# A change to a kernel

A Trainium2 kernel in raw Bass. Each change is traced through the code before it is run; then its result is given, and at the end why.

## The inputs

From the reference program:

~~~python
D_MODEL = 1024
BATCH = 1
SEQ = 256
DEPTH = 1
N_HEADS = 8
HEAD_DIM = 128
ATTN_WIDTH = N_HEADS * HEAD_DIM
ROPE_THETA = 10000.0
IDX_HEADS = 8
IDX_DIM = 64
IDX_TOPK_MAX = 256
Q_BLOCK = 32
SGU_GROUPS = 8
SGU_WIDTH = 1024
SGU_GROUP_DIM = SGU_WIDTH // SGU_GROUPS
CHUNK = 128
N_GROUPS = 4
EXPERTS_PER_GROUP = 8
N_EXPERTS = N_GROUPS * EXPERTS_PER_GROUP
TOP_K_INNER = 2
D_EXPERT = 256
NORM_EPS = 1e-6
SPLIT_SIZES = (ATTN_WIDTH, ATTN_WIDTH, ATTN_WIDTH,
               IDX_HEADS * IDX_DIM, IDX_DIM, IDX_HEADS,
               SGU_WIDTH, SGU_WIDTH,
               D_MODEL, D_MODEL)
D_IN_PROJ = sum(SPLIT_SIZES)
HEAD_DIM_2 = 64
A_HEADS = 4
B_HEADS = 4
C_HEADS = 8
C_KV_HEADS = 2
A_W = A_HEADS * HEAD_DIM_2
B_W = B_HEADS * HEAD_DIM_2
C_QW = C_HEADS * HEAD_DIM_2
C_KVW = C_KV_HEADS * HEAD_DIM_2
N_BRANCH = 3
IN_SIZES = (A_W, A_W, A_W, B_W, B_W, B_W, B_HEADS, C_QW, C_KVW, C_KVW, D_MODEL, D_MODEL, D_MODEL)
IN_COLS = sum(IN_SIZES)
MOBA_BLOCK = 256
def setup_inputs(seed=0):
    out = dict(first_inputs(seed))
    for name, value in second_inputs(seed + 1).items():
        if name != "x":
            out[name + "_2"] = value
    return out
def setup_inputs(seed=0):
    import zlib
    import numpy as np
    out = dict(_drawn_inputs(seed))
    spreads = {}
    factors = {'sgu_norm_g': 2.796,
     'b_router_group': 4.862,
     'b_router_expert': 3.831,
     'ln1_2': 2.712,
     'sinks_2': 5.041,
     'conv_b_2': 3.824,
     'ln2_2': 3.273}
    for name, (base, spread) in spreads.items():
        noise = np.random.default_rng([zlib.crc32(name.encode()), seed]).standard_normal(out[name].shape)
        drawn = base * np.exp(spread * noise) if base else spread * noise
        out[name] = __import__('jax').numpy.asarray(drawn.astype(out[name].dtype))
    for name, factor in factors.items():
        out[name] = (out[name] * factor).astype(out[name].dtype)
    return out
~~~

## The kernel

This version passes the check below. Parts that the changes do not touch are left out, as marked.

~~~python
import numpy as np
import concourse.bass as bass
from concourse import mybir
from contextlib import ExitStack
P = 128
S = 256
NT = S // P
D = 1024
KT = D // P
HEADS = 8
IDX_HEADS = 8
IDX_DIM = 64
# ... lines 13 to 15 left out
EXPERTS = 32
FE = 256
BANK = 512
UNIT = 512
STAGES = 2
QUAD = 4
TOPK_ROUNDS = SELECT // 8
POOL_SPLITS = (("pc", 0), ("wo2", 0))
CAP = P // QUAD
QUADS = EXPERTS // QUAD
# ... lines 26 to 64 left out
def schedule():
# ... lines 66 to 184 left out
    for n, u in enumerate(units):
# ... lines 186 to 189 left out
        u["size"] = {"kiwi": KT * P, "kvc": KT * 260}.get(u["name"], KT * UNIT)
# ... lines 191 to 195 left out
def two_blocks(nc, a, out):
# ... lines 197 to 202 left out
    with ctx:
        def sb(name, shape, dt=fp32):
            return ctx.enter_context(nc.sbuf_tensor(name, shape, dt))
        def sem(name):
            return ctx.enter_context(nc.semaphore(name))
# ... lines 208 to 214 left out
        stage = at_kib("stage", 0, [P, STAGES, KT * UNIT])
        w_hi = at_kib("w_hi", 32, [P, STAGES, KT * UNIT], r32)
        w_lo = at_kib("w_lo", 64, [P, STAGES, KT * UNIT], r32)
        moe_ring = at_kib("moe_ring", 0, [P, 3, 2 * KT * UNIT])
        up_odd = at_kib("up_odd", 136, [P, 2, KT // 2, UNIT])
        up_odd_c = at_kib("up_odd_c", 96, [P, KT // 2, UNIT])
        up_odd_d = at_kib("up_odd_d", 152, [P, KT // 2, UNIT])
        down_odd_a = at_kib("down_odd_a", 176, [P, 2, 2, D])
        down_odd_b = at_kib("down_odd_b", 104, [P, 2, 2, D])
        h_tok = at_kib("h_tok", 96, [P, NT, D])
# ... lines 225 to 232 left out
        v_tok = at_kib("v_tok", 136, [P, NT, D])
# ... lines 234 to 236 left out
        sv = at_kib("sv", 152, [P, NT * D])
        sv_tok = sv[:, :].rearrange("p (t d) -> p t d", t=NT)
        gate_sv = sv[:, :].rearrange("p (f t) -> p f t", t=S)
        down_hi = at_kib("down_hi", 152, [P, 2 * D], r32)
        gate_ga = at_kib("gate_ga", 160, [P, KT, S])
        sgu_bias = gate_ga[:, 4:8, :].rearrange("p f t -> p (f t)")
        down_lo = at_kib("down_lo", 160, [P, 2 * D], r32)
        down_hi9 = at_kib("down_hi9", 0, [P, 2 * D], r32)
        down_lo9 = at_kib("down_lo9", 8, [P, 2 * D], r32)
        y_tok = at_kib("y_tok", 104, [P, NT, D])
        y_junk = at_kib("y_junk", 112, [P, NT, D])
# ... lines 248 to 250 left out
        wide_g = at_kib("wide_g", 160, [P, D])
        choice = at_kib("choice", 192, [P, NT, D])
        router_rows = at_kib("router_rows", 164, [P, S])
        mreg = at_kib("mreg", 168, [P, NT * D])
# ... lines 255 to 257 left out
        rope_a = mreg[:, 0:2 * BANK].rearrange("p (b n) -> p b n", b=2)
        rope_b = mreg[:, 2 * BANK:4 * BANK].rearrange("p (b n) -> p b n", b=2)
# ... lines 260 to 264 left out
        sgu_raw = oreg[:, 0:D].rearrange("p (g s) -> p g s", g=8)
        sgu_wt = oreg[:, D:2 * D].rearrange("p (g t) -> p g t", g=8)
# ... lines 267 to 269 left out
        stage_b = at_kib("stage_b", 176, [P, KT * UNIT])
# ... lines 271 to 281 left out
        forget = [v_tok[:, 0, 640:D], v_tok[:, 1, 640:D], qk[:, 13 * S:13 * S + 384], qk[:, 13 * S + 384:16 * S]]
# ... lines 283 to 296 left out
        ss, ms, rstd, nwt, half_neg, ss_g, rstd2 = [cell(NT) for _ in range(7)]
        freq, sinks, b_f = cell(2), cell(8), cell(4)
        nmax, sums, rinv, esink = cell(4), cell(4), cell(4), cell(4)
        m8 = cell(16)
        sgu_mv, sgu_st = cell(4), cell(24)
        logf, lf2, cum = cell(8), cell(8), cell(8)
        npass_i = cell(1).bitcast(i32)
        rows_a, rows_b = qk[:, 0:P], qk[0:88, P:2 * P]
        rel_lhs, bucket = qk[0:34, 2 * P:2 * P + 12], qk[0:34, 512:512 + SKEW]
        rel_row = qk[0:12, 1024:1024 + SKEW]
        pos_i = k_feat[:, 0, :].bitcast(i32)
        ang, turns = k_feat[:, 1:3, :], k_feat[:, 3:5, :]
        lg = choice[:, 0, 0:72].rearrange("p (t e) -> p t e", t=NT)
        g_cell = [choice[:, 0, 128 + 16 * n:136 + 16 * n].rearrange("p (t g) -> p t g", t=NT) for n in range(8)]
        e_cell = [choice[:, 1, 64 * n:64 * n + 64].rearrange("p (t e) -> p t e", t=NT) for n in range(10)]
        one_cell = [choice[:, 0, 320 + 2 * n:322 + 2 * n] for n in range(16)]
        pick = qk[:, 0:256].rearrange("p (t e c) -> p t e c", t=NT, e=QUAD)
        pick_gate = qk[:, 256:512].rearrange("p (t e c) -> p t e c", t=NT, e=QUAD)
        spread = qk[:, 512:768]
        xg = qk[:, 768:1792].rearrange("p (k c) -> p k c", k=KT)
        silu_g, act_tok = qk[:, 1792:2048], qk[:, 2048:2304]
        act_feat = qk[:, 2304:2560].rearrange("p (f c) -> p f c", f=2)
        y_slots = qk[:, 2560:3584]
        conv = qk[:, 0:2048].rearrange("p (b m t) -> p b m t", b=2, m=4)
        silu_ff = qk[:, 2048:3072].rearrange("p (b n) -> p b n", b=2)
        ps = ctx.enter_context(nc.psum_tensor("ps", [P, 8, BANK], fp32))
        bias_rows = nc.dram_tensor("bias_rows", [12, COPIES, SKEW], fp32).ap()
        loaded = [sem(f"loaded{n}") for n in range(STAGES)]
        hi_ready, lo_ready, pool_lo_ready = sem("hi_ready"), sem("lo_ready"), sem("pool_lo_ready")
        act_split, dve_split = sem("act_split"), sem("dve_split")
        router_in, router_done = sem("router_in"), sem("router_done")
        router_zero, rows_ready = sem("router_zero"), sem("rows_ready")
        gain_in, vec_in, tab_in, misc_in, pos_in = sem("gain_in"), sem("vec_in"), sem("tab_in"), sem("misc_in"), sem("pos_in")
        x_in = [sem(f"x_in{n}") for n in range(NT)]
        bias_out, bias_in, normf_in, lnf_in, out_done = sem("bias_out"), sem("bias_in"), sem("normf_in"), sem("lnf_in"), sem("out_done")
        pj_full, at_full = sem("pj_full"), sem("at_full")
        pj_free = [sem(f"pj_free{n}") for n in range(4)]
        at_free = [sem(f"at_free{n}") for n in range(4)]
        dve_done, act_done, pool_done = sem("dve_done"), sem("act_done"), sem("pool_done")
        consts_ready = sem("consts_ready")
        vec_ready = sem("vec_ready")
        relrow_ready = sem("relrow_ready")
        squares, pow_ready, xs_ready, norm_tr = sem("squares"), sem("pow_ready"), sem("xs_ready"), sem("norm_tr")
        xf_act, xf_dve = sem("xf_act"), sem("xf_dve")
        ang_ready, trig_ready = sem("ang_ready"), sem("trig_ready")
        rope_parts, rope_added = sem("rope_parts"), sem("rope_added")
        score_added, score_ready = sem("score_added"), sem("score_ready")
        causal_ready, picked, mask_ready = sem("causal_ready"), sem("picked"), sem("mask_ready")
        sgu_var, sgu_pow, sgu_normed = sem("sgu_var"), sem("sgu_pow"), sem("sgu_normed")
        sguw_masked, mixed = sem("sguw_masked"), sem("mixed")
        lmax_ready, exp_done, rinv_ready = sem("lmax_ready"), sem("exp_done"), sem("rinv_ready")
        p_normed, av_hi = sem("p_normed"), sem("av_hi")
        gated, pab_added, merged_ready, h_ready = sem("gated"), sem("pab_added"), sem("merged_ready"), sem("h_ready")
# ... lines 350 to 355 stand in the diff
        silu_ready, act_ready, act_tr, actf_ready = sem("silu_ready"), sem("act_ready"), sem("act_tr"), sem("actf_ready")
        down_a, down_b, y_a, y_b, scattered = sem("down_a"), sem("down_b"), sem("y_a"), sem("y_b"), sem("scattered")
        scaled, squares_g, ms_ready, rstd_ready = sem("scaled"), sem("squares_g"), sem("ms_ready"), sem("rstd_ready")
        logf_ready, exp_f, ln_f, forget_ready, cum_ready = sem("logf_ready"), sem("exp_f"), sem("ln_f"), sem("forget_ready"), sem("cum_ready")
        esink_ready = sem("esink_ready")
        ff_up_in, ff_down_in = [sem(f"ff_up_in{n}") for n in range(2)], [sem(f"ff_down_in{n}") for n in range(2)]
        ff_hi, ff_lo, ffd_hi, ffd_lo = sem("ff_hi"), sem("ff_lo"), sem("ffd_hi"), sem("ffd_lo")
        ff_act_hi, ff_act_lo = sem("ff_act_hi"), sem("ff_act_lo")
        ff_up, ff_tap, ff_half, ff_conv, ff_silu, ff_act, ff_down = sem("ff_up"), sem("ff_tap"), sem("ff_half"), sem("ff_conv"), sem("ff_silu"), sem("ff_act"), sem("ff_down")
        ff_down0 = sem("ff_down0")
        y_ready = [sem(f"y_ready{n}") for n in range(NT)]
        block = ctx.enter_context(nc.Block())
        class Chain:
            def __init__(self, eng, done):
                self.eng, self.done, self.n = eng, done, 0
            def step(self, ins):
                self.n += 1
                ins.then_inc(self.done, 1)
                self.eng.wait_ge(self.done, self.n)
        def pj_wait_free(eng, n):
            if n >= 4:
                eng.wait_ge(pj_free[n % 4], n // 4)
        def at_wait_free(eng, n):
            if n >= 4:
                eng.wait_ge(at_free[n % 4], n // 4)
        def wait_read(eng, op, kind, i):
            n = where[kind, i]
            for b in range(4):
                if n >= b:
                    eng.wait_ge((pj_free if op == "pj" else at_free)[b], (n - b) // 4 + 1)
        def norm_bank(i, b):
            at = next(n for n, s in enumerate(steps) if s["op"] == "norm" and s["i"] == i)
            after = next(s for s in steps[at:] if s["op"] in ("pj", "ffn"))
            return (after.get("n", 0) + b) % 4
        def wait_split(eng, n, half=1):
            done = [s for s in steps if s["op"] == "split" and (s["unit"], s["half"]) <= (n, half)]
            pool = sum(s["pool"] for s in done)
            first = 2 if n > 0 else half + 1
            eng.wait_ge(lo_ready, first + len(done) - pool)
            if pool:
                eng.wait_ge(pool_lo_ready, pool)
        def col(tensor, base, u):
            if isinstance(u, int):
                return tensor[:, base + 2 * u:base + 2 * u + 1]
            return tensor[:, bass.ds(u * 2 + base, 1)]
        def staged(n):
            return stage[:, units[n]["stage"], :]
        def staged3(n, cols=UNIT):
            return staged(n)[:, 0:KT * cols].rearrange("p (k c) -> p k c", c=cols)
        def parts(n, cols=UNIT):
            return [w[:, n % STAGES, 0:KT * UNIT // cols * cols].rearrange("p (k c) -> p k c", c=cols) for w in (w_hi, w_lo)]
        def ff_stage(p):
            return stage_b[:, :] if p == 0 else stage[:, 0, :]
        def ff_down_pair(u):
            if not isinstance(u, int) or u < FFN_UNITS - 2:
                return down_hi[:, :], down_lo[:, :]
            if u == FFN_UNITS - 2:
                return down_hi9[:, :], down_lo9[:, :]
            return w_hi[:, 0, 0:2 * D], w_lo[:, 0, 0:2 * D]
        def ff_down_stage(p):
            return stage[:, 1, 2 * D * p:2 * D * (p + 1)]
        def head2(h):
            if h < HEADS_A:
                return "a", h // 2, 2 + h // 2, h % 2, h * HD2, h
            if h < HEADS_A + HEADS_B:
                b = h - HEADS_A
                return "b", 4 + b // 2, 6 + b // 2, b % 2, 256 + b * HD2, b
            c = h - HEADS_A - HEADS_B
# ... lines 424 to 434 stand in the diff
        def out2(h):
            kind, qt, _, half, _, _ = head2(h)
            return slice(half * HD2, half * HD2 + HD2), {"a": qt, "b": qt - 2, "c": qt - 4}[kind]
        @block.sync
        def _(eng):
            w_in = a["w_in"][0].rearrange("(k p) n -> p k n", p=P)
            w_in2 = a["w_in_2"][0].rearrange("(k p) n -> p k n", p=P)
            wa = a["w_branch_a"][0].rearrange("(k p) n -> p k n", p=P)
            wb = a["w_branch_b"][0].rearrange("(k p) n -> p k n", p=P)
            wo = a["w_out"][0].rearrange("(k p) n -> p k n", p=P)
            wo2 = a["w_o_2"][0].rearrange("(k p) n -> p k n", p=P)
            first = {"qi": QI0, "q": Q0, "k": K0, "v": V0, "su": SU0, "sv": SV0, "ga": GA0, "gb": GB0}
            def load(n):
                u = units[n]
                name, i, full = u["name"], u["i"], loaded[u["stage"]]
                if name == "kiwi":
                    eng.dma_start(staged3(n, P), w_in[:, :, KI0:KI0 + P]).then_inc(full, 16)
                elif name in first:
                    c = first[name] + i * UNIT
                    eng.dma_start(staged3(n), w_in[:, :, c:c + UNIT]).then_inc(full, 16)
                elif name in ("wa", "wb", "wo", "wo2"):
                    w = {"wa": wa, "wb": wb, "wo": wo, "wo2": wo2}[name]
                    eng.dma_start(staged3(n), w[:, :, i * UNIT:(i + 1) * UNIT]).then_inc(full, 16)
                elif name == "kvc":
                    dst = staged3(n, 260)
                    eng.dma_start(dst[:, :, 0:256], w_in2[:, :, KC0:KC0 + 256]).then_inc(full, 16)
                    eng.dma_start(dst[:, :, 256:260], w_in2[:, :, FB0:FB0 + 4]).then_inc(full, 16)
                elif name in ("qka", "vaqb", "kbvb"):
                    c = {"qka": 0, "vaqb": 512, "kbvb": 1024}[name]
                    eng.dma_start(staged3(n), w_in2[:, :, c:c + UNIT]).then_inc(full, 16)
                elif name == "qc":
                    dst = staged(n).rearrange("p (k i j c) -> p k i j c", k=KT, j=2, c=HD2)
                    src = w_in2[:, :, QC0:QC0 + UNIT].rearrange("p k (j i c) -> p k j i c", j=2, c=HD2)
                    for j in range(2):
                        for k in range(KT):
                            eng.dma_start(dst[:, k, :, j, :], src[:, k, j, :, :]).then_inc(full, 16)
                elif name == "g2":
                    c = GATE0 + i * UNIT
                    eng.dma_start(staged3(n), w_in2[:, :, c:c + UNIT]).then_inc(full, 16)
                elif name == "pab":
                    dst = staged(n).rearrange("p (k c) -> p k c", c=D)
                    eng.dma_start(dst[:, 0:2, :], a["w_pa_2"][0].rearrange("(k p) n -> p k n", p=P)).then_inc(full, 16)
                    eng.dma_start(dst[:, 2:4, :], a["w_pb_2"][0].rearrange("(k p) n -> p k n", p=P)).then_inc(full, 16)
                elif name == "pc":
                    dst = staged(n).rearrange("p (k c) -> p k c", c=D)
                    src = a["w_pc_2"][0].rearrange("(j k p) n -> j p k n", j=2, p=HD2)
                    for j in range(2):
                        eng.dma_start(dst[j * HD2:(j + 1) * HD2, :, :], src[j]).then_inc(full, 16)
            x_view = a["x"][0].rearrange("(t p) d -> p t d", p=P)
            for t in range(NT):
                eng.dma_start(h_tok[:, t, :], x_view[:, t, :]).then_inc(x_in[t], 16)
            eng.dma_start(rows_a[0:8], a["norm1_g"][0].rearrange("(f p) -> f p", p=P)).then_inc(gain_in, 16)
            def small_loads():
                rows = [(rows_a[8:16], a["sgu_norm_g"][0]), (rows_a[24:32], a["ln1_2"][0]),
                        (rows_a[32:40], a["ln2_2"][0]), (rows_a[40:84], a["conv_b_2"][0]), (rows_a[84:128], a["conv_w_2"][0, 0])]
                for dst, src in rows:
                    eng.dma_start(dst, src.rearrange("(f p) -> f p", p=P)).then_inc(vec_in, 16)
                for s in range(2):
                    eng.dma_start(rows_a[16 + 4 * s:20 + 4 * s], a["norm2_g"][0, s * BANK:(s + 1) * BANK].rearrange("(p k) -> k p", k=4),
                                  allow_slow_non_contiguous=True).then_inc(vec_in, 16)
                eng.dma_start(rows_b, a["conv_w_2"][0, 1:3].rearrange("w (f p) -> (w f) p", p=P)).then_inc(vec_in, 16)
                eng.dma_start(rel_lhs[0:32], a["rel_bias_2"]).then_inc(tab_in, 16)
                eng.dma_start(rel_lhs[32:34], a["c_masked"]).then_inc(tab_in, 16)
                eng.dma_start(bucket, a["c_bucket"]).then_inc(tab_in, 16)
                eng.dma_start(sgu_raw, a["sgu_w"][0].rearrange("g t s -> t g s")).then_inc(misc_in, 16)
                eng.dma_start(sgu_bias, a["sgu_b"][0].rearrange("g t -> (g t)").unsqueeze(0).broadcast_to([P, D])).then_inc(misc_in, 16)
                eng.dma_start(b_router[:, 0:GROUPS], a["b_router_group"].broadcast_to([P, GROUPS])).then_inc(misc_in, 16)
                eng.dma_start(b_router[:, GROUPS:], a["b_router_expert"].broadcast_to([P, EXPERTS])).then_inc(misc_in, 16)
                eng.dma_start(b_f, a["b_f_2"].broadcast_to([P, HEADS_B])).then_inc(misc_in, 16)
                eng.dma_start(sinks, a["sinks_2"].broadcast_to([P, HEADS_C])).then_inc(misc_in, 16)
# ... lines 505 to 531 stand in the diff
                if n >= STAGES:
                    wait_split(eng, n - STAGES)
                load(n)
                if n == units_one - 2:
                    eng.wait_ge(pj_full, where["wa", 3] + 1)
                    load_up(1, 1, 0, low)
                    load_down(1, 1, low)
            assert units_one % STAGES == 0 and STAGES == 2
            wait_split(eng, units_one - 2)
            load_up(0, 0, 0, low)
            eng.wait_ge(merged_ready, 4)
            eng.wait_ge(router_zero, 1)
            for s in range(2):
                k = slice(4 * s, 4 * s + 4)
                eng.dma_start(w_router[:, k, 0:GROUPS],
                              a["w_router_group"][0].rearrange("(s p k) n -> s p k n", s=2, p=P)[s]).then_inc(router_in, 16)
                eng.dma_start(w_router[:, k, GROUPS:GROUPS + EXPERTS],
                              a["w_router_expert"][0].rearrange("(s p k) n -> s p k n", s=2, p=P)[s]).then_inc(router_in, 16)
            wait_split(eng, units_one - 1)
            load_up(0, 0, 0, high)
            eng.wait_ge(pj_full, units[units_one - 2]["read"])
            load_up(0, 0, 1, low)
            load_down(0, 0, low)
            eng.wait_ge(pj_full, units[units_one - 1]["read"])
            load_up(0, 0, 1, high)
            load_down(0, 0, high)
            eng.wait_ge(norm_tr, 8)
            load_up(1, 1, 0, range(2, 3))
            eng.wait_ge(pj_full, where["router", 0] + 1)
            load_up(1, 1, 0, range(3, 4))
            load_down(1, 1, high)
            load_rest(0)
            eng.wait_ge(npass_ready, 1)
            passes = eng.value_load(npass_i[0:1, 0:1], min_val=1, max_val=S // CAP)
            with eng.If(passes > 1):
                with eng.Fori(1, passes) as r:
# ... lines 568 to 578 stand in the diff
                    eng.wait_ge(bias_out, 16)
                    eng.wait_ge(down_b, passes * QUADS)
                    for p in range(0, P, COPIES):
                        skewed = bass.AP(bias_rows.tensor, P - 1 - p, [[SKEW - 1, COPIES], [COPIES * SKEW, 12], [1, S]])
                        eng.dma_start(bias2[p:p + COPIES], skewed).then_inc(bias_in, 16)
                if n < units_one + STAGES:
                    eng.wait_ge(up_a, passes * QUADS)
                else:
                    wait_split(eng, n - STAGES)
                load(n)
            w_up2 = a["w_up_2"][0].rearrange("(k p) (b n) -> b p k n", p=P, b=2)
            w_down2 = a["w_down_2"][0].rearrange("(f p) n -> p f n", p=P)
            def load_ff(u, p):
                static = isinstance(u, int)
                if not static or u >= 2:
                    eng.wait_ge(ff_lo, u * 2 - 2)
                cols = slice(u * 256, u * 256 + 256) if static else bass.ds(u * 256, 256)
                for b in range(2):
                    dst = ff_stage(p).rearrange("p (k b c) -> p k b c", k=KT, b=2)[:, :, b, :]
                    eng.dma_start(dst, w_up2[b][:, :, cols]).then_inc(ff_up_in[p], 16)
                if not static or u >= 2:
                    eng.wait_ge(ffd_lo, u - 1)
                rows = slice(2 * u, 2 * u + 2) if static else bass.ds(u * 2, 2)
                eng.dma_start(ff_down_stage(p).rearrange("p (m c) -> p m c", m=2), w_down2[:, rows, :]).then_inc(ff_down_in[p], 16)
            assert len(units) % 2 == 1
            eng.wait_ge(dve_split, 12)
            wait_split(eng, len(units) - 2)
            load_ff(0, 0)
            wait_split(eng, len(units) - 1)
            load_ff(1, 1)
            eng.wait_ge(h_ready, 8)
            eng.dma_start(wide_g2, a["ln_f_2"].unsqueeze(0).broadcast_to([P, D])).then_inc(lnf_in, 16)
            with eng.Fori(1, FFN_UNITS // 2) as i:
                load_ff(i * 2, 0)
                load_ff(i * 2 + 1, 1)
            load_ff(FFN_UNITS - 1, 0)
            eng.wait_ge(y_ready[0], 1)
            eng.dma_start(out[0].rearrange("(t p) d -> p t d", p=P)[:, 0, :], y_tok[:, 0, :]).then_inc(out_done, 16)
            eng.wait_ge(out_done, 16 * NT)
        @block.tensor
        def _(eng):
            mm = eng.matmul
            eng.wait_ge(consts_ready, 3)
            def three(out, still, moving, first, last):
                mm(out, still[0], moving[0], start=first, stop=False)
                mm(out, still[0], moving[1], start=False, stop=False)
                return mm(out, still[1], moving[0], start=False, stop=last)
            coming = []
            def wait_coming(k):
                while coming and coming[0][0] <= k:
                    coming.pop(0)[1]()
            def by_features(bank, c0, w, c, x=(x_hi, x_lo), f0=0, k0=0, kt=KT):
                for k in range(kt):
# ... lines 632 to 641 left out
            def fill_pj(s):
# ... lines 643 to 654 left out
                if s["unit"] is not None:
                    w = parts(s["unit"], {"kiwi": P, "kvc": 260, "pab": D, "pc": D}.get(kind, UNIT))
# ... lines 657 to 676 left out
                elif kind in ("v", "sv"):
                    last = by_tokens(bank, 0, BANK, i % 2, w, 0)
# ... lines 679 to 688 left out
                elif kind in ("wo", "wo2"):
                    last = by_tokens(bank, 0, BANK, i % 2, w, 0)
# ... lines 691 to 757 left out
                        q, k = qk2_feat[rows, qt, :], qk2_feat[rows, kt, :]
                    mm(ps[:, bank, 0:P], q[:, 0:P], k[:, 0:P], start=True, stop=True)
                    last = mm(ps[:, bank, P:384], q[:, P:S], k[:, :], start=True, stop=True)
                elif kind == "pt":
                    eng.wait_ge(p_normed, i + 1)
                    for c in range(3):
                        last = eng.transpose(ps[:, bank, c * P:(c + 1) * P], lp[:, i % 2, c * P:(c + 1) * P], ident[:, :])
                elif kind == "av":
                    wait_read(eng, "at", "pt", i)
                    if i == 0:
                        wait_read(eng, "pj", "v", 3)
                    if i < HEADS:
                        o, v0, v1 = ps[:, bank, 0:S], v_tok[:, 0, i * P:(i + 1) * P], v_tok[:, 1, i * P:(i + 1) * P]
                    else:
                        _, _, _, half, c, _ = head2(i - HEADS)
                        o = ps[half * HD2:half * HD2 + HD2, bank, 0:S]
                        v0, v1 = v_tok[:, 0, c:c + HD2], v_tok[:, 1, c:c + HD2]
                    mm(o, v0, ptb[:, i % 2, 0:S], start=True, stop=False)
                    last = mm(o[:, P:S], v1, ptb[:, i % 2, S:384], start=False, stop=True)
                elif kind == "cum":
                    eng.wait_ge(logf_ready, 1)
                    lf = logf.rearrange("p (t h) -> p t h", t=NT)
                    for t in range(NT):
                        for j in range(t + 1):
                            last = mm(ps[:, bank, 4 * t:4 * t + 4], tri[:, (t - j) * P:(t - j + 1) * P], lf[:, j, :],
                                      start=(j == 0), stop=(j == t))
                elif kind == "cumrow":
                    lf = logf.rearrange("p (t h) -> p t h", t=NT)
                    mm(ps[:, bank, 0:S], lf[:, 0, i:i + 1].broadcast_to([P, P]), tri[:, :], start=True, stop=False)
                    last = mm(ps[:, bank, P:S], lf[:, 1, i:i + 1].broadcast_to([P, P]), tri[:, 0:P], start=False, stop=True)
                last.then_inc(at_full, 1)
            def residual_into_psum():
                for b in range(4):
                    fills = sum(1 for s in steps[:steps.index(cur)] if s["op"] == "at" and s["n"] % 4 == b)
                    eng.wait_ge(at_free[b], fills)
                before = sum(1 for s in steps[:steps.index(cur)] if s.get("kind") in ("wo", "wo2"))
                eng.wait_ge(h_ready, before)
                for t in range(NT):
                    for hf in range(2):
                        mm(ps[:, 4 + 2 * t + hf, :], ident[:, :], h_tok[:, t, hf * BANK:(hf + 1) * BANK],
                           start=True, stop=False, skip_group_check=True)
            def norm(i):
                for t in range(NT):
                    eng.wait_ge(xs_ready, NT * i + t + 1)
                    for k in range(KT):
                        bank, c = norm_bank(i, k // 2), (k % 2) * S + t * P
                        fills = sum(1 for s in steps[:steps.index(cur)] if s["op"] == "pj" and s["n"] % 4 == bank)
                        if t == 0 and k % 2 == 0 and fills:
                            eng.wait_ge(pj_free[bank], fills)
                        last = eng.transpose(ps[:, bank, c:c + P], xs_tok[:, t, k * P:(k + 1) * P], ident[:, :])
                        if t == NT - 1 and k % 2 == 1:
                            last.then_inc(norm_tr, 1)
                    if t == 0 and i in (1, 3):
# ... lines 811 to 817 stand in the diff
                for half in range(2):
                    for kk in range(4):
                        k = 4 * half + kk
                        for t in range(NT):
                            last = mm(ps[:, half, kk * P:(kk + 1) * P], xs_tok[:, t, k * P:(k + 1) * P],
                                      pick[:, t, :, :].rearrange("p e c -> p (e c)"), start=(t == 0), stop=(t == 1))
                    last.then_inc((gather_a, gather_b)[half], 1)
                eng.wait_ge(gate_pick_ready, it + 1)
                eng.wait_ge(actf_ready, it + 1)
                for t in range(NT):
                    last = eng.transpose(ps[:, 3, t * P:(t + 1) * P],
                                         pick_gate[:, t, :, :].rearrange("p e c -> p (e c)"), ident[:, :])
                last.then_inc(spread_full, 1)
                eng.wait_ge(act_ready, it + 1)
                for half in range(2):
# ... lines 833 to 845 stand in the diff
                for f in range(2):
# ... lines 847 to 858 stand in the diff
                for half in range(2):
                    eng.wait_ge((y_a, y_b)[half], it + 2)
                    for t in range(NT):
                        last = mm(ps[:, 4 + 2 * t + half, :], spread[:, t * P:(t + 1) * P],
                                  y_slots[:, half * BANK:(half + 1) * BANK], start=False, stop=False,
                                  skip_group_check=True)
                last.then_inc(scattered, 1)
            def moe():
                for primed in (y_a, y_b, act_ready, actf_ready, spread_full, scattered):
                    eng.sem_inc(primed, 1)
# ... lines 869 to 877 stand in the diff
                def up(u, p):
                    eng.wait_ge(ff_lo, u * 2 + 2)
                    if not isinstance(u, int) or u >= 2:
                        eng.wait_ge(ff_conv, u)
                    w = parts(1 - p)
                    for m in range(4):
                        last = by_features(2 * p + m // 2, (m % 2) * S, w, m * P)
                    last.then_inc(ff_up, 1)
                def down(u, p):
                    eng.wait_ge(ffd_lo, u + 1)
                    eng.wait_ge(ff_act_lo, u + 1)
                    pair = ff_down_pair(u)
                    order = [(m, t, hf) for m in range(2) for t in range(NT) for hf in range(2)]
                    if isinstance(u, int) and u == FFN_UNITS - 1:
                        order = [(m, t, hf) for t in range(NT) for hf in range(2) for m in range(2)]
                    for m, t, hf in order:
                        still = [x[:, p, m, t * P:(t + 1) * P] for x in (act_hi, act_lo)]
                        c = m * D + hf * BANK
                        moving = [x[:, c:c + BANK] for x in pair]
                        for b, f in ((0, 0), (0, 1), (1, 0)):
                            last = mm(ps[:, 4 + 2 * t + hf, :], still[b], moving[f], start=False, stop=False,
                                      skip_group_check=True)
                        if isinstance(u, int) and u == FFN_UNITS - 1 and (m, t, hf) == (1, 0, 1):
                            last.then_inc(ff_down0, 1)
                    last.then_inc(ff_down, 1)
                up(0, 0)
                with eng.Fori(0, (FFN_UNITS - 3) // 2) as i:
                    up(i * 2 + 1, 1)
                    down(i * 2, 0)
                    up(i * 2 + 2, 0)
                    down(i * 2 + 1, 1)
                up(FFN_UNITS - 2, 1)
                up(FFN_UNITS - 1, 0)
                down(FFN_UNITS - 3, 0)
                down(FFN_UNITS - 2, 1)
                down(FFN_UNITS - 1, 0)
            for cur in steps:
                if cur["op"] == "pj":
                    fill_pj(cur)
                elif cur["op"] == "at":
                    fill_at(cur)
                elif cur["op"] == "norm":
                    norm(cur["i"])
                elif cur["op"] == "moe":
                    moe()
                elif cur["op"] == "ffn":
                    ffn()
        @block.scalar
        def _(eng):
            act = eng.activation
            chain = Chain(eng, act_done)
            eng.dma_start(pos_i, a["positions"][0:1, :].broadcast_to([P, S])).then_inc(pos_in, 16)
            eng.dma_start(freq, a["c_freq"]).then_inc(pos_in, 16)
# ... lines 931 to 973 left out
            def evac_pj(s):
# ... lines 975 to 980 left out
                if kind == "v":
                    act(v_tok[:, i % 2, (i // 2) * BANK:(i // 2 + 1) * BANK], src, ACT.Copy).then_inc(free, 1)
                elif kind == "sv":
                    act(sv_tok[:, i % 2, (i // 2) * BANK:(i // 2 + 1) * BANK], src, ACT.Gelu_apprx_tanh).then_inc(free, 1)
# ... lines 985 to 1064 left out
            def moe():
                eng.wait_ge(pj_full, where["router", 0] + 1)
                eng.dma_start(wide_g[:, :], a["norm_f_g"].unsqueeze(0).broadcast_to([P, D])).then_inc(normf_in, 16)
                eng.wait_ge(npass_ready, 1)
                passes = eng.value_load(npass_i[0:1, 0:1], min_val=1, max_val=S // CAP)
                with eng.Fori(0, passes) as r:
                    with eng.Fori(0, QUADS) as q:
                        it = r * QUADS + q
                        eng.wait_ge(spread_full, it + 2)
                        eng.wait_ge(scattered, it + 1)
                        act(spread, ps[:, 3, 0:S], ACT.Copy).then_inc(spread_ready, 1)
                        eng.wait_ge(up_full, it + 1)
                        act(silu_g, ps[:, 2, 0:S], ACT.Silu).then_inc(silu_ready, 1)
                        eng.wait_ge(act_tr, it + 1)
                        act(act_feat, ps[:, 3, S:2 * S].rearrange("p (f c) -> p f c", f=2), ACT.Copy).then_inc(actf_ready, 1)
                        eng.wait_ge(down_a, it + 1)
                        act(y_slots[:, 0:BANK], ps[:, 0, :], ACT.Copy).then_inc(y_a, 1)
                squares_of_psum(scattered, passes * QUADS + 1)
# ... lines 1083 to 1090 left out
            def ff_split_up(u, p):
# ... lines 1092 to 1096 left out
                for half in range(2):
                    cols = slice(half * KT * UNIT // 2, (half + 1) * KT * UNIT // 2)
                    act(w_hi[:, 1 - p, cols], ff_stage(p)[:, cols], ACT.Copy).then_inc(ff_hi, 1)
            def ffn():
# ... lines 1101 to 1129 left out
                with eng.Fori(0, (FFN_UNITS - 3) // 2) as i:
# ... lines 1131 to 1139 left out
            for s in steps:
# ... lines 1141 to 1166 left out
                elif s["op"] == "last":
                    eng.wait_ge(rstd_ready, 2)
                    eng.wait_ge(scaled, 4)
                    act(y_tok[:, 1, BANK:D], h_tok[:, 1, BANK:D], ACT.Copy, scale=rstd[:, 1:2]).then_inc(y_ready[1], 1)
# ... lines 1171 to 1173 left out
        def _(eng):
# ... lines 1175 to 1230 left out
            def ff_split_up(u, p):
                for half in range(2):
                    eng.wait_ge(ff_hi, u * 2 + half + 1)
                    cols = slice(half * KT * UNIT // 2, (half + 1) * KT * UNIT // 2)
# ... lines 1235 to 1293 left out
            def evac_pj(s):
# ... lines 1295 to 1330 left out
                elif kind in ("wo", "wo2"):
                    eng.wait_ge(pj_full, n + 1)
                    t, hf = i % 2, i // 2
                    part = h_tok[:, t, hf * BANK:(hf + 1) * BANK]
# ... lines 1335 to 1528 left out
            def sgunorm():
# ... lines 1530 to 1533 left out
                for t in range(NT):
                    for hf in range(2):
                        last = eng.bn_stats(st[:, t, hf, :], sv_tok[:, t, hf * BANK:(hf + 1) * BANK])
# ... lines 1537 to 1547 left out
            def moe():
# ... lines 1549 to 1551 left out
                with eng.Fori(0, passes) as r:
                    with eng.Fori(0, QUADS) as q:
                        it = r * QUADS + q
                        eng.wait_ge(spread_full, it + 1)
                        slots = iota32.unsqueeze(1).broadcast_to([P, QUAD, CAP])
                        for t in range(NT):
                            of = rank[:, t, bass.ds(q * QUAD, QUAD)].unsqueeze(2).broadcast_to([P, QUAD, CAP])
                            last = tt(pick[:, t, :, :], slots, of, ALU.is_equal)
                        last.then_inc(pick_ready, 1)
                        eng.wait_ge(pick_ready, it + 1)
                        for t in range(NT):
                            of = gate[:, t, bass.ds(q * QUAD, QUAD)].unsqueeze(2).broadcast_to([P, QUAD, CAP])
                            last = tt(pick_gate[:, t, :, :], pick[:, t, :, :], of, ALU.mult)
                        last.then_inc(gate_pick_ready, 1)
                        for half in range(2):
                            eng.wait_ge((gather_a, gather_b)[half], it + 1)
# ... lines 1568 to 1570 left out
                        eng.wait_ge(silu_ready, it + 1)
                        tt(act_tok, silu_g, ps[:, 2, S:2 * S], ALU.mult).then_inc(act_ready, 1)
                        eng.wait_ge(down_b, it + 1)
                        eng.tensor_copy(y_slots[:, BANK:2 * BANK], ps[:, 1, :]).then_inc(y_b, 1)
# ... lines 1575 to 1577 left out
                scale_psum(scattered, passes * QUADS + 1, wide_g[:, :], normf_in)
            def ffn():
# ... lines 1580 to 1609 left out
                with eng.Fori(0, (FFN_UNITS - 3) // 2) as i:
# ... lines 1611 to 1621 left out
            def between_norm():
# ... lines 1623 to 1627 left out
                step(ts(ms, ms, 1.0 / D, EPS, ALU.mult, ALU.add))
# ... lines 1629 to 1637 left out
            def last_norm(t):
# ... lines 1639 to 1643 left out
                n = (D, BANK)[t]
# ... lines 1645 to 1673 left out
        def _(eng):
# ... lines 1675 to 1689 left out
            def power(count, tile=slice(0, NT)):
                eng.wait_ge(squares, count)
                step(eng.tensor_scalar(ms[:, tile], ss[:, tile], 1.0 / D, EPS, ALU.mult, ALU.add))
# ... lines 1693 to 1755 left out
def kernel(**inputs):
# ... lines 1757 to 1760 left out
    for name, value in list(inputs.items()) + list(shape_constants().items()):
# ... lines 1762 to 1764 left out
    y = nc.dram_tensor("out_y", (1, S, D), mybir.dt.float32, kind="ExternalOutput").ap()
# ... lines 1766 to 1768 left out
~~~

## The check

Each version is built for the chip and then run in the instruction-level simulator with its race detector on. The run must end, and the outputs must be finite and agree with the reference within bounds. A version can fail by a data race, a semaphore race, a deadlock, NaN or inf, wrong values, a read of memory that it has not written, or a refusal by the build. The simulator fills memory that was never written with NaN and refuses most reads of bytes that still belong to an earlier tile.

## Change 1, to the kernel above

~~~diff
--- before.py
+++ after.py
@@ -350,6 +350,7 @@
         router_exp, sel_ready, npass_ready = sem("router_exp"), sem("sel_ready"), sem("npass_ready")
         pos_updated = sem("pos_updated")
         moe_in = [sem(f"moe_in{n}") for n in range(5)]
+        up_last_in, down_last_in = sem("up_last_in"), sem("down_last_in")
         pick_ready, gate_pick_ready = sem("pick_ready"), sem("gate_pick_ready")
         gather_a, gather_b, spread_full, spread_ready = sem("gather_a"), sem("gather_b"), sem("spread_full"), sem("spread_ready")
         xg_a, xg_b, up_a, up_full = sem("xg_a"), sem("xg_b"), sem("up_a"), sem("up_full")
@@ -424,11 +425,18 @@
             return "c", 8 + c % 4, 12, c // 4, 512 + (c // 4) * HD2, HEADS_A + c
         moe_up = [moe_ring[:, n, :].rearrange("p (e k c) -> p e k c", e=QUAD, k=4) for n in range(2)]
         moe_down = moe_ring[:, 2, :].rearrange("p (e f c) -> p e f c", e=QUAD, f=2)
-        def expert_up(p, half, j):
+        up_last = [x[:, n, :, :].rearrange("p f c -> p (f c)").rearrange("p (k c) -> p k c", c=UNIT)
+                   for x in (down_odd_a, down_odd_b) for n in range(2)]
+        down_last = [moe_up[1][:, j, :, :].rearrange("p k c -> p (k c)").rearrange("p (f c) -> p f c", c=D) for j in range(QUAD)]
+        def expert_up(p, half, j, last=False):
+            if last and half == 1:
+                return up_last[j]
             if (p, half) == (1, 0):
                 return up_odd[:, j, :, :] if j < 2 else (up_odd_c, up_odd_d)[j - 2][:, :, :]
             return moe_up[half][:, j, :, :]
-        def expert_down(p, j):
+        def expert_down(p, j, last=False):
+            if last:
+                return down_last[j]
             if p == 0:
                 return moe_down[:, j, :, :]
             return (down_odd_a if j < 2 else down_odd_b)[:, j % 2, :, :]
@@ -505,27 +513,33 @@
             w_up = a["w_expert_in"][0].rearrange("e (s p k) n -> s p e k n", s=2, p=P)
             w_down = a["w_expert_out"][0].rearrange("e (p f) n -> p e f n", p=P)
             low, high = range(0, 2), range(2, 4)
-            def load_up(q, p, half, experts=range(QUAD)):
+            def load_up(q, p, half, experts=range(QUAD), last=False):
                 for j in experts:
                     e = slice(q * QUAD + j, q * QUAD + j + 1) if isinstance(q, int) else bass.ds(q * QUAD + j, 1)
                     src = w_up[half][:, e, :, :].rearrange("p e k n -> p (e k n)")
-                    eng.dma_start(expert_up(p, half, j).rearrange("p k n -> p (k n)"), src).then_inc(moe_in[4 if (p, half) == (1, 0) else half], 16)
-            def load_down(q, p, experts=range(QUAD)):
+                    eng.dma_start(expert_up(p, half, j, last).rearrange("p k n -> p (k n)"), src).then_inc(up_last_in if last else moe_in[4 if (p, half) == (1, 0) else half], 16)
+            def load_down(q, p, experts=range(QUAD), last=False):
                 for j in experts:
                     e = slice(q * QUAD + j, q * QUAD + j + 1) if isinstance(q, int) else bass.ds(q * QUAD + j, 1)
                     src = w_down[:, e, :, :].rearrange("p e f n -> p (e f n)")
-                    eng.dma_start(expert_down(p, j).rearrange("p f n -> p (f n)"), src).then_inc(moe_in[2 + p], 16)
+                    eng.dma_start(expert_down(p, j, last).rearrange("p f n -> p (f n)"), src).then_inc(down_last_in if last else moe_in[2 + p], 16)
             def load_rest(it0):
-                with eng.Fori(0, QUADS // 2 - 1) as i:
+                def next_quad(i, p):
+                    eng.wait_ge(up_a, i * 2 + 1 + p + it0)
+                    load_up(i * 2 + 2 + p, p, 0)
+                    eng.wait_ge(up_full, i * 2 + 1 + p + it0)
+                    load_up(i * 2 + 1 + p, 1 - p, 1)
+                    eng.wait_ge(down_b, i * 2 + 1 + p + it0)
+                with eng.Fori(0, QUADS // 2 - 2) as i:
                     for p in range(2):
-                        eng.wait_ge(up_a, i * 2 + 1 + p + it0)
-                        load_up(i * 2 + 2 + p, p, 0)
-                        eng.wait_ge(up_full, i * 2 + 1 + p + it0)
-                        load_up(i * 2 + 1 + p, 1 - p, 1)
-                        eng.wait_ge(down_b, i * 2 + 1 + p + it0)
+                        next_quad(i, p)
                         load_down(i * 2 + 2 + p, p)
+                next_quad(QUADS // 2 - 2, 0)
+                load_down(QUADS - 2, 0)
+                next_quad(QUADS // 2 - 2, 1)
+                load_up(QUADS - 1, 1, 1, last=True)
                 eng.wait_ge(up_full, QUADS - 1 + it0)
-                load_up(QUADS - 1, 1, 1)
+                load_down(QUADS - 1, 1, last=True)
             for n in range(units_one):
                 if n == STAGES:
                     small_loads()
@@ -568,11 +582,11 @@
                     eng.wait_ge(up_a, r * QUADS)
                     load_up(0, 0, 0)
                     load_up(1, 1, 0)
-                    eng.wait_ge(up_full, r * QUADS)
+                    eng.wait_ge(down_b, r * QUADS - 1)
+                    load_down(0, 0)
+                    eng.wait_ge(down_b, r * QUADS)
                     load_up(0, 0, 1)
-                    for p in range(2):
-                        eng.wait_ge(down_b, r * QUADS - 1 + p)
-                        load_down(p, p)
+                    load_down(1, 1)
                     load_rest(r * QUADS)
             for n in range(units_one, len(units)):
                 if n == units_one + STAGES:
@@ -811,7 +825,7 @@
                         residual_into_psum()
                 for k in range(KT):
                     coming.append((k, lambda k=k: eng.wait_ge(xf_dve, KT * i + max(k, 1) + 1)))
-            def quad(it, p):
+            def quad(r, it, p, final=False):
                 eng.wait_ge(pick_ready, it + 1)
                 eng.wait_ge(y_a, it + 1)
                 eng.wait_ge(y_b, it + 1)
@@ -833,13 +847,15 @@
                     eng.wait_ge((xg_a, xg_b)[half], it + 1)
                     if half == 0:
                         eng.wait_ge(moe_in[(0, 4)[p]], it * 32 + (64, 32)[p])
+                    elif final:
+                        eng.wait_ge(up_last_in, r * 64 + 64)
                     else:
-                        eng.wait_ge(moe_in[1], it * 64 + 64)
+                        eng.wait_ge(moe_in[1], (it - r) * 64 + 64)
                     for kk in range(4):
                         k = 4 * half + kk
                         for j in range(QUAD):
                             last = mm(ps[CAP * j:CAP * (j + 1), 2, :], xg[:, k, CAP * j:CAP * (j + 1)],
-                                      expert_up(p, half, j)[:, kk, :], start=(k == 0), stop=(k == KT - 1),
+                                      expert_up(p, half, j, final)[:, kk, :], start=(k == 0), stop=(k == KT - 1),
                                       skip_group_check=True)
                     last.then_inc((up_a, up_full)[half], 1)
                 eng.wait_ge(act_ready, it + 2)
@@ -847,12 +863,17 @@
                     last = eng.transpose(ps[:, 3, S + f * P:S + (f + 1) * P], act_tok[:, f:2 * P:2], ident[:, :])
                 last.then_inc(act_tr, 1)
                 eng.wait_ge(actf_ready, it + 2)
-                eng.wait_ge(moe_in[2 + p], (it - p) * (8 * QUAD) + 16 * QUAD)
+                if final:
+                    eng.wait_ge(down_last_in, r * 64 + 64)
+                elif p == 0:
+                    eng.wait_ge(moe_in[2], it * 32 + 64)
+                else:
+                    eng.wait_ge(moe_in[3], (it - r * 2) * 32 + 32)
                 for half in range(2):
                     for f in range(2):
                         for j in range(QUAD):
                             last = mm(ps[CAP * j:CAP * (j + 1), half, :], act_feat[:, f, CAP * j:CAP * (j + 1)],
-                                      expert_down(p, j)[:, f, half * BANK:(half + 1) * BANK], start=(f == 0), stop=(f == 1),
+                                      expert_down(p, j, final)[:, f, half * BANK:(half + 1) * BANK], start=(f == 0), stop=(f == 1),
                                       skip_group_check=True)
                     last.then_inc((down_a, down_b)[half], 1)
                 eng.wait_ge(spread_ready, it + 1)
@@ -869,9 +890,11 @@
                 eng.wait_ge(npass_ready, 1)
                 passes = eng.value_load(npass_i[0:1, 0:1], min_val=1, max_val=S // CAP)
                 with eng.Fori(0, passes) as r:
-                    with eng.Fori(0, QUADS // 2) as i:
+                    with eng.Fori(0, QUADS // 2 - 1) as i:
                         for p in range(2):
-                            quad(r * QUADS + i * 2 + p, p)
+                            quad(r, r * QUADS + i * 2 + p, p)
+                    quad(r, r * QUADS + QUADS - 2, 0)
+                    quad(r, r * QUADS + QUADS - 1, 1, True)
             def ffn():
                 for primed in (ff_conv, ff_down):
                     eng.sem_inc(primed, 1)
~~~

### Trace

1. Hunks, in order.
- Semaphores: `up_last_in` and `down_last_in` are added.
- Views: `up_last` is made of four pieces of `down_odd_a/b`. `down_last` is made of four pieces of `moe_up[1]`. `expert_up` and `expert_down` take `last`.
- Loader: `load_up`/`load_down` take `last`. `load_rest` runs its loop two trips instead of three, then a written-out tail for quads 6 and 7.
- Later-pass prologue: `load_up(0, 0, 1)` moves behind `down_b`.
- Tensor `quad`: takes `r` and `final`, with new thresholds on `moe_in[1]` and `moe_in[3]` and waits on the two new semaphores.
- Tensor `moe`: the inner loop runs three trips, then quads 6 and 7 are written out.

2. Addresses. `moe_ring` slots are 2*8*512*4 = 32 KiB. So `moe_up[0]` is 0-32, `moe_up[1]` 32-64 and `moe_down` 64-96 KiB. `down_odd_a` is 176-192 and `down_odd_b` is 104-120. Nothing new is allocated, so space does not grow.

3. Shapes. `x[:, n, :, :]` is [P, 2, 1024], flattened to 2048 and split with c=512 into [P, 4, 512], which is what `[:, kk, :]` and the DMA's "p k n" view need. The comprehension gives a0, a1, b0, b1, four disjoint 8 KiB pieces. `moe_up[1][:, j]` is [P, 4, 512], becoming [P, 2, 1024], which suits `[:, f, half*BANK:...]`. Both flattenings are contiguous and the bytes match the old sources in order. Loader and reader use the same helper with the same flag. The matmul operands remain SBUF, with unchanged output partitions and banks.

4. Loader for pass 0, it0 = 0. Trip i=0, p=0: `up_a` ≥ 1, up half 0 of quad 2; `up_full` ≥ 1, half 1 of quad 1; `down_b` ≥ 1, down of quad 2. Trip i=1, p=1: `up_a` ≥ 4, half 0 of quad 5; `up_full` ≥ 4, half 1 of quad 4; `down_b` ≥ 4, down of quad 5. Tail p=0: thresholds 5, half 0 of quad 6, half 1 of quad 5, down of quad 6. Tail p=1: thresholds 6, half 0 of quad 7, half 1 of quad 6, then `load_up(QUADS - 1, 1, 1, last=True)`. Last: `up_full` ≥ 7, down of quad 7. Every piece of quads 0-7 is loaded exactly once.

5. Does the early up load overwrite weights still read? Quad 5's down weights are in `down_odd_a/b`. The load stands behind `down_b` ≥ 6, incremented by quad 5's last matmul of half 1. `down_b` is not in the primed list, so 6 means quads 0-5. The Trainium skill's TensorE page says matmuls start and complete in program order, so half 0's reads are over too. That closes it.

6. Does the last down load overwrite quad 6's half-1 up weights in `moe_up[1]`? It waits for `up_full` ≥ 7, i.e. quad 6. The previous DMA into those bytes was observed by quad 6's `moe_in[1]` wait, so the two DMA writes are ordered as well.

7. Counts on `moe_in[1]`: 64 per quad for seven quads, 448 per pass. The wait is `(it - r) * 64 + 64`: it=0 gives 64, it=6 gives 448, and it=8, r=1 gives 512 = 448 + 64. Exact.

8. Counts on `moe_in[3]`: quads 1, 3, 5, 192 per pass. `(it - r * 2) * 32 + 32`: it=1 gives 64, it=5 gives 192; it=9, r=1 gives 256 = 192 + 64. Exact. `moe_in[2]` sees four even quads, 256 per pass; `it * 32 + 64` gives 64 at 0, 256 at 6, 320 at 8. `moe_in[0]` and `moe_in[4]` keep four loads of 64 each per pass and their old thresholds hold.

9. New semaphores: four DMAs times 16 each per pass, against `r * 64 + 64`. Could an early increment of a later batch satisfy an earlier wait, as the DMA page warns for shared semaphores? Each later batch is issued only after a PE count that follows the wait on the earlier batch; the next pass's `up_last_in` batch is beyond `down_b` ≥ 8r + 6. No mixing.

10. Deadlock. Quad 7's half 1 needs a load behind quad 5's `down_b`; the sync queue has already issued quad 6's half 0, half 1 and down before needing `up_full` ≥ 7. Quad 6 can therefore finish, and both last loads go out before quad 7 needs them. No cycle.

11. Later passes, r=1. `up_a` ≥ 8 frees `moe_up[0]` and the odd half-0 buffers. `down_b` ≥ 7 covers quad 6, the last reader of `moe_down`, before `load_down(0, 0)`. `down_b` ≥ 8 covers quad 7's reads of `down_last`, before `load_up(0, 0, 1)` writes `moe_up[1]`. `load_down(1, 1)` overwrites `up_last`, read by quad 7 before its down matmuls. The removed `up_full` wait is implied by the stronger one. Quad 0 of the new pass needs only these loads, issued before `load_rest`, so progress holds; the loader's waits refer to the previous pass only.

12. After the MoE. `load(n)` for the first two units waits only for `up_a` ≥ passes * 8. It writes `stage`, 0-32 KiB, i.e. `moe_up[0]`. The last down weights are in 32-64 KiB, so that early load does not touch them.

13. `w_hi` is at 32-64 KiB, now read by the last quad's down matmuls instead of its up matmuls. Who writes it next, and after what? The ordinary split code is left out. In the printed code, the scalar `moe()` waits for `down_a` each quad and ends in `squares_of_psum(scattered, passes * QUADS + 1)`; the vector `moe()` waits for `down_b` at it + 1 and ends in a `scale_psum` on the same count. `scattered` is primed with 1, so that count means all quads have scattered, hence finished down. A scalar or vector split after `moe()` in program order is safe. `POOL_SPLITS` lists two later half-splits, counted by `pool_lo_ready`, which points to `w_lo`. The unseen lines could matter only if a writer of `w_hi` bypassed these engines.

14. Areas 104-120 and 176-192 are last read earlier than before (up instead of down of quad 7), so later writers such as `y_tok`, `y_junk` and `stage_b` gain slack.

15. Tensor control flow. Inner loop trips 0-2 give quads 0-5; then 8r+6 with p=0 and 8r+7 with p=1, final. The other engines' loops still run eight quads with the same counts. The `it - r` expressions subtract one loop value from another; the printed code subtracts only constants, a small builder risk with no line against it.

16. Weighing: no fault found. The riskiest new access is quad 7's down weights in `moe_up[1]`. Its load is guarded by `up_full` ≥ 7, its reads by `down_last_in`, and its reuse by `down_b` ≥ 8r in the next pass and by the `scattered` count after the MoE. The forecast is a pass, with residual doubt on the left-out split code.

Verdict before the run: it passes the check (chance of passing: 87 in 100).

### Result

The version was refused by the build.

~~~text
negative_wait: it waits on a semaphore against a negative constant, or a register that may be negative, for which a chip waits for ever: leave such a wait out: ['PE_tmp_3038', 'PE_tmp_3138', 'PE_tmp_3169', 'PE_tmp_3254']
loaded_wait: it waits on a semaphore against a value that is loaded from memory and that nothing bounds; a chip waits for ever on a negative one: load it with value_load(min_val=, max_val=), which asserts them, or wait against max(value, 0): ['PE_tmp_3038', 'PE_tmp_3138', 'PE_tmp_3169', 'PE_tmp_3254']
~~~

## Trying a fix

Step 15 named this risk. The four `PE_tmp` registers, each under `negative_wait` and `loaded_wait`, match four waits subtracting `r`: three emissions on `moe_in[1]`, one on `moe_in[3]`. Passing the quad's number within the pass lets every threshold be a sum of nonnegative terms with the same value.

~~~diff
--- before.py
+++ after.py
@@ -826,5 +826,6 @@
                 for k in range(KT):
                     coming.append((k, lambda k=k: eng.wait_ge(xf_dve, KT * i + max(k, 1) + 1)))
-            def quad(r, it, p, final=False):
+            def quad(r, q, p, final=False):
+                it = r * QUADS + q
                 eng.wait_ge(pick_ready, it + 1)
                 eng.wait_ge(y_a, it + 1)
@@ -851,5 +852,5 @@
                         eng.wait_ge(up_last_in, r * 64 + 64)
                     else:
-                        eng.wait_ge(moe_in[1], (it - r) * 64 + 64)
+                        eng.wait_ge(moe_in[1], r * (64 * (QUADS - 1)) + q * 64 + 64)
                     for kk in range(4):
                         k = 4 * half + kk
@@ -869,5 +870,5 @@
                     eng.wait_ge(moe_in[2], it * 32 + 64)
                 else:
-                    eng.wait_ge(moe_in[3], (it - r * 2) * 32 + 32)
+                    eng.wait_ge(moe_in[3], r * (32 * (QUADS - 2)) + q * 32 + 32)
                 for half in range(2):
                     for f in range(2):
@@ -893,7 +894,7 @@
                     with eng.Fori(0, QUADS // 2 - 1) as i:
                         for p in range(2):
-                            quad(r, r * QUADS + i * 2 + p, p)
-                    quad(r, r * QUADS + QUADS - 2, 0)
-                    quad(r, r * QUADS + QUADS - 1, 1, True)
+                            quad(r, i * 2 + p, p)
+                    quad(r, QUADS - 2, 0)
+                    quad(r, QUADS - 1, 1, True)
             def ffn():
                 for primed in (ff_conv, ff_down):
~~~

The counts stay 64 to 448 on `moe_in[1]` and 64 to 192 on `moe_in[3]` in pass 0, with 448 and 192 added per pass, and no loop value is subtracted any more. No wait, view or load moves. The remaining risk is a second fault that the refusal hid, most likely a left-out writer of `w_hi` or a race on the reused buffers; the printed guards cover the known accesses, so a pass is expected. Chance of passing: 87 in 100.

The patched version passed the check.

The run confirms that the build accepts the four rewritten waits and that the simulated run ends without a race and with the right values; the patched version was not run on a chip. The patch removes the refusal with the thresholds unchanged: every wait asks for the same count as before, so the program does the same, and only the form of the expression, which the build judges, is different. It adds no order and gives up no part of the change. The printed lines show no other place to mend, and the hunks were tested only together.

## Why change 1 failed

The rule comes from the message: a wait value must not be a negative constant, a register that may be negative, or a loaded value that nothing bounds.

By arithmetic neither wait is negative: with `it = 8r + q` both are at least 64. The builder likely bounds `it` and `r` separately. With `max_val=S // CAP` equal to 8, r reaches 7, and a least `it` of 0 minus 7 gives -384 for the first wait. That internal calculation is not printed.

Before the change, `it * 64 + 64` subtracted nothing and `(it - p)` took off only a Python constant.

On a chip. The build refuses this version, so no program exists and nothing reaches a chip.

The trace in hindsight. Step 15 reached the place and let it go: "The `it - r` expressions subtract one loop value from another; the printed code subtracts only constants, a small builder risk with no line against it." It named the risk but worked out no bound. Step 16 then said "no fault found", which was false, and left this risk out of its doubts.

Steps 7 and 8 worked out true values (64, 448, 512 and 64, 192, 256). Those numbers recount correctly and the patched version keeps them, but they show only that the value is non-negative, not that separate bounds prove it.

The printed code gave the hint: `r` is bounded only through `value_load(..., min_val=1, max_val=S // CAP)`, and bounding `it` and `r` apart gives a negative minimum in both new waits.

To carry over. When a change puts a difference of two runtime values into a semaphore wait, bound each value separately as well as working out the true result. If that minimum is below zero, as with `it - r` where `it` contains `r * QUADS`, the build may refuse the wait although it can never be negative.
